# A change to a kernel

A Trainium2 kernel in Tile for eight cores. Each change is traced through the code before it is run; then its result is given, and at the end why.

## The inputs

From the reference program:

~~~python
D_MODEL = 2048
BATCH = 1
SEQ = 256
DEPTH = 2
N_META = 16
FNET_HEADS = 4
FNET_HEAD_DIM = D_MODEL // 8
FNET_WIDTH = FNET_HEADS * FNET_HEAD_DIM
CONV_HEADS = 4
CONV_HEAD_DIM = D_MODEL // 8
CONV_WIDTH = CONV_HEADS * CONV_HEAD_DIM
CONV_KERNEL = 31
SC_WIDTH = D_MODEL
SC_KERNEL = 3
D_FF = 4 * D_MODEL
N_EVEN = (DEPTH + 1) // 2
N_ODD = DEPTH // 2
AB_IN = FNET_WIDTH + 2 * CONV_WIDTH
AB_OUT = FNET_WIDTH + CONV_WIDTH
EPS = 1e-6
kernel_name = "hybrid_fnet_conformer_shortconv_encoder"
_drawn_inputs = setup_float32
def setup_float32(seed: int = 0) -> dict:
    key = jax.random.key(0)
    ks = jax.random.split(key, 20)
    nrm = jax.random.normal
    f32 = jnp.float32
    d = D_MODEL
    return {
        "x": nrm(ks[0], (BATCH, SEQ, d), f32),
        "meta_tokens": nrm(ks[1], (N_META, d), f32),
        "norm_mix_g": 1.0 + 0.02 * nrm(ks[2], (DEPTH, d), f32),
        "norm_mlp_g": 1.0 + 0.02 * nrm(ks[3], (DEPTH, d), f32),
        "norm_final_g": 1.0 + 0.02 * nrm(ks[4], (d,), f32),
        "ab_w_in": nrm(ks[5], (N_EVEN, d, AB_IN), f32) * d ** -0.5,
        "ab_w_out": nrm(ks[6], (N_EVEN, AB_OUT, d), f32) * AB_OUT ** -0.5,
        "ab_conv_w": nrm(ks[7], (N_EVEN, CONV_KERNEL, CONV_WIDTH), f32) * CONV_KERNEL ** -0.5,
        "ab_conv_b": 0.01 * nrm(ks[8], (N_EVEN, CONV_WIDTH), f32),
        "ab_ln_g": 1.0 + 0.02 * nrm(ks[9], (N_EVEN, CONV_WIDTH), f32),
        "ab_ln_b": 0.01 * nrm(ks[10], (N_EVEN, CONV_WIDTH), f32),
        "c_w_in": nrm(ks[11], (N_ODD, d, 3 * SC_WIDTH), f32) * d ** -0.5,
        "c_conv_w": nrm(ks[12], (N_ODD, SC_KERNEL, SC_WIDTH), f32) * SC_KERNEL ** -0.5,
        "c_w_out": nrm(ks[13], (N_ODD, SC_WIDTH, d), f32) * SC_WIDTH ** -0.5,
        "mlp_w1": nrm(ks[14], (DEPTH, d, D_FF), f32) * d ** -0.5,
        "mlp_w2": nrm(ks[15], (DEPTH, D_FF, d), f32) * D_FF ** -0.5,
    }
def setup_float32(seed=0):
    import zlib
    import numpy as np
    out = dict(_drawn_inputs(seed))
    spreads = {}
    factors = {'norm_final_g': 8.161,
     'ab_conv_b': 6.285,
     'ab_ln_g': 4.769,
     'ab_ln_b': 26.333,
     'norm_mlp_g': 4.056}
    for name, (base, spread) in spreads.items():
        noise = np.random.default_rng([zlib.crc32(name.encode()), seed]).standard_normal(out[name].shape)
        drawn = base * np.exp(spread * noise) if base else spread * noise
        out[name] = __import__('jax').numpy.asarray(drawn.astype(out[name].dtype))
    for name, factor in factors.items():
        out[name] = (out[name] * factor).astype(out[name].dtype)
    return out
def setup_inputs():
    return {k: jnp.asarray(v).astype(jnp.bfloat16) for k, v in setup_float32(0).items()}
~~~

## The kernel

This version passes the check below.

~~~python
import numpy as np
import ml_dtypes
from concourse import mybir, bass
BF = mybir.dt.bfloat16
F32 = mybir.dt.float32
ALU = mybir.AluOpType
ACT = mybir.ActivationFunctionType
AX = mybir.AxisListType
G8 = [list(range(8))]
D = 2048
L = 272
EPS = 1e-6
CS = [17, 16]
NA, NB = 136, 128
NT = NA + NB
def input_shard_spec():
    ax = ("core_a", "core_b", "hbm")
    return {
        "ab_conv_w": (None, None, ax),
        "ab_conv_b": (None, ax),
        "ab_ln_g": (None, ax),
        "ab_ln_b": (None, ax),
        "c_conv_w": (None, None, ax),
        "c_w_out": (None, ax, None),
        "mlp_w1": (None, None, ax),
        "mlp_w2": (None, ax, None),
    }
def _consts():
    nat_of_tile = np.concatenate([np.arange(16, 272), np.arange(0, 16)])
    slot = []
    for s in range(8):
        slot += [16 + 16 * s + i for i in range(16)] + [15 if s == 0 else 144]
    slot = np.array(slot + list(range(144, 272)))
    ang = 2 * np.pi * ((nat_of_tile[:, None] * slot[None, :]) % L) / L
    cl = np.cos(ang) / np.sqrt(L)
    sl = -np.sin(ang) / np.sqrt(L)
    dft = np.zeros((128, 3, 2, NT))
    for t in range(3):
        n = 128 if t < 2 else 16
        dft[:n, t, 0] = cl[t * 128:t * 128 + n]
        dft[:n, t, 1] = sl[t * 128:t * 128 + n]
    e = np.arange(256)
    a2 = 2 * np.pi * ((e[:, None] * e[None, :]) % 256) / 256
    cd = np.cos(a2) / 16
    sd = np.sin(a2) / 16
    core = np.zeros((8, 128, 514))
    msk = np.zeros((8, 8, 128))
    for r in range(8):
        h = r % 2
        rows = slice(h * 128, (h + 1) * 128)
        core[r, :, 0:256] = cd[rows]
        core[r, :, 256:512] = sd[rows]
        core[r, :, 512] = 1.0 if r == 0 else 0.0
        core[r, :, 513] = 0.0 if r == 0 else 1.0
        q = r // 2
        msk[r, 2 * q:2 * q + 2] = 1.0 / 256
    b = ml_dtypes.bfloat16
    return (dft.reshape(128, -1).astype(b), core.astype(b), msk.astype(np.float32), np.eye(128).astype(b))
def kernel(tc, ins, outs):
    nc = tc.nc
    dft_np, core_np, msk_np, id_np = _consts()
    dft_d = nc.inline_tensor(dft_np, name="k_dft")
    core_d = nc.inline_tensor(core_np, name="k_core")
    msk_d = nc.inline_tensor(msk_np, name="k_msk")
    id_d = nc.inline_tensor(id_np, name="k_id")
    pid = nc.partition_id()
    out = outs[0]
    V, S, P_ = nc.vector, nc.scalar, nc.gpsimd
    def mm(o, lhsT, rhs, start, stop):
        nc.tensor.matmul(o, lhsT, rhs, start=start, stop=stop)
    with tc.sbuf_pool(name="cst", bufs=1) as cst, \
         tc.sbuf_pool(name="wts", bufs=1) as wts, \
         tc.sbuf_pool(name="act", bufs=1) as act, \
         tc.sbuf_pool(name="rot", bufs=2) as rot, tc.sbuf_pool(name="one", bufs=1) as one, \
         tc.psum_pool(name="pm", bufs=6) as pm, \
         tc.psum_pool(name="psm", bufs=2) as psm, \
         tc.manual_schedule():
        x2 = ins["x"].rearrange("o t d -> (o t) d")
        ident = cst.tile([128, 128], BF, name="ident")
        nc.sync.dma_start(out=ident[:], in_=id_d[:, :])
        b0 = wts.tile([128, 2, D], BF, name="b0", tag="W1b0")
        b1 = wts.tile([128, 15, L], BF, name="b1", tag="W1b1")
        b2 = wts.tile([128, 2, D], BF, name="b2", tag="W1b2")
        b3 = wts.tile([128, L + 6 * NT + D], BF, name="b3", tag="W1b3")
        xn = b0
        xm = b2[0:16, 0, :]
        xo = b2[0:34, 1, :]
        xg = [b1[:, k, :] for k in range(15)] + [b3[:, 0:L]]
        dft = b3[:, L:L + 6 * NT].rearrange("p (a b c) -> p a b c", a=3, b=2)
        junk = b3[:, L + 6 * NT:]
        xsrc = x2.rearrange("(t p) d -> p t d", p=128)
        nc.sync.dma_start(out=xn[:, :, 0:1024], in_=xsrc[:, :, 0:1024])
        nc.sync.dma_start(out=xm, in_=ins["meta_tokens"][:, :])
        nc.sync.dma_start(out=xn[:, :, 1024:2048], in_=xsrc[:, :, 1024:2048])
        pe1 = cst.tile([63, 128], BF, name="pe1")
        pe2 = cst.tile([57, 128], BF, name="pe2")
        S.dma_start(out=pe1[0:32, :], in_=ins["norm_mix_g"].rearrange("l (k p) -> (l k) p", p=128))
        S.dma_start(out=pe1[32:63, :], in_=ins["ab_conv_w"].rearrange("o k c -> (o k) c"))
        P_.dma_start(out=pe2[0:32, :], in_=ins["norm_mlp_g"].rearrange("l (k p) -> (l k) p", p=128))
        P_.dma_start(out=pe2[32:48, :], in_=ins["norm_final_g"].rearrange("(k p) -> k p", p=128))
        P_.dma_start(out=pe2[48:49, :], in_=ins["ab_ln_g"][:, :])
        P_.dma_start(out=pe2[49:50, :], in_=ins["ab_ln_b"][:, :])
        P_.dma_start(out=pe2[50:56, :], in_=ins["c_conv_w"].rearrange("o t (h c) -> (o t h) c", c=128))
        P_.dma_start(out=pe2[56:57, :], in_=ins["ab_conv_b"][:, :])
        P_.dma_start(out=xo[0:16, :], in_=x2[bass.ds(pid * 16, 16), :])
        P_.dma_start(out=xo[16:32, :], in_=x2[bass.ds(pid * 16 + 128, 16), :])
        P_.dma_start(out=xo[32:33, :], in_=ins["meta_tokens"][15:16, :])
        P_.dma_start(out=xo[33:34, :], in_=x2[128:129, :])
        s0a = wts.tile([128, 2, 16, 128], BF, name="s0a", tag="S0a")
        s0b = wts.tile([128, 2, D], BF, name="s0b", tag="S0b")
        s0c = wts.tile([128, 2, D], BF, name="s0c", tag="S0c")
        win = [s0a[:, 0], s0a[:, 1], s0c[:, 0, :].rearrange("p (k c) -> p k c", k=16)]
        wof, woc = s0b, s0c[:, 1, :]
        wsrc = ins["ab_w_in"].rearrange("o (k p) c -> p (o k) c", p=128)
        wos = ins["ab_w_out"].rearrange("o r c -> (o r) c")
        for g in (2, 1, 0):
            nc.sync.dma_start(out=win[g], in_=wsrc[:, :, bass.ds(pid * 128 + g * 1024, 128)])
        nc.sync.dma_start(out=dft.rearrange("p a b c -> p (a b c)"), in_=dft_d[:, :])
        cored = cst.tile([128, 514], BF, name="cored")
        nc.sync.dma_start(out=cored[:], in_=core_d[bass.ds(pid, 1), :, :].rearrange("o p f -> (o p) f"))
        msk = cst.tile([8, 128], F32, name="msk")
        nc.sync.dma_start(out=msk[:], in_=msk_d[bass.ds(pid, 1), :, :].rearrange("o p f -> (o p) f"))
        for et in range(2):
            nc.sync.dma_start(out=wof[:, et, :], in_=wos[bass.ds((pid // 2) * 256 + et * 128, 128), :])
        nc.sync.dma_start(out=woc, in_=wos[bass.ds(pid * 128 + 1024, 128), :])
        def w1_src(l, c):
            return ins["mlp_w1"].rearrange("l (k p) c -> l p k c", p=128)[l][:, :, c * 256:(c + 1) * 256]
        def w2_src(l, c):
            return ins["mlp_w2"].rearrange("l (k p) c -> l p k c", p=128)[l][:, :, c * 512:(c + 1) * 512]
        def chunk(shape, name, tag, src, gate):
            t = wts.tile(shape, BF, name=name, tag=tag)
            if gate == "act":
                S.copy(t[0:1, 0, 0:1], one_b[:])
            elif gate is not None:
                gate.memset(t[0:1, 0, 0:1], 0.0)
            nc.sync.dma_start(out=t[:], in_=src)
            return t
        def w1c(l, c, tag, gate=None):
            return chunk([128, 16, 256], f"w1_{l}_{c}", f"{tag}{c}", w1_src(l, c), gate)
        def w2c(l, c, tag, gate=None):
            return chunk([128, 8, 512], f"w2_{l}_{c}", f"{tag}{c}", w2_src(l, c), gate)
        w1_0, w2_0, w1_1, w2_1 = [], [], [], []
        rcvb = [act.tile([128, 8, 272], BF, name=f"rcv{i}") for i in range(2)]
        hnb = {}
        def hn_buf(i):
            hnb[i] = act.tile([128, 8, 272], BF, name=f"hn{i}", tag=f"hn{i}")
            return hnb[i]
        misc = act.tile([128, 1088], F32, name="misc", tag="hn2")
        msc3 = act.tile([128, 1088], F32, name="msc3", tag="hn3")
        class Group:
            def __init__(self, sems, shared):
                self.cm = tc.collective(replica_groups=G8, shared_outs=shared, sems=sems)
                self.cx = self.cm.__enter__()
                self.i = 0
            def send(self, dst, src, **kw):
                sem = self.cx.sems[self.i]
                self.i += 1
                inc = self.cx.remote_dma_broadcast_einops(dst, src, remote_sem=sem, **kw)
                return lambda: self.cx.wait_inc(sem, inc, acquire=[dst])
            def close(self):
                self.cm.__exit__(None, None, None)
        def a2a(g, snd, dst):
            return g.send(dst, snd[:].rearrange("p s m c -> p s (m c)"), rearrange="R p S f -> S p R f")
        def allg(g, src, dst):
            return g.send(dst, src, repeat="R p f -> S p R f")
        def rows(g, src, dst):
            return g.send(dst, src, repeat="R p f -> S (R p) f")
        srf = [msc3[0:8, 260:520], msc3[0:8, 780:1036]]
        stf = [msc3[0:1, 0:260], msc3[0:1, 520:776]]
        hn_buf(0)
        hn_buf(1)
        CF = [272, 256]
        G = Group(8, [srf[0], srf[1], rcvb[0][:], rcvb[1][:, :, 0:256], hnb[0][:], hnb[1][:, :, 0:256]])
        ones_f = cst.tile([128, 128], F32, name="ones_f")
        V.memset(ones_f[:], 1.0)
        one_b = cst.tile([1, 1], BF, name="one_b")
        V.memset(one_b[:], 1.0)
        zero = cst.tile([128, 512], BF, name="zero")
        V.memset(zero[:], 0.0)
        def warm(n):
            for _ in range(n):
                p = psm.tile([128, 512], F32, name="pwarm", tag="sm")
                mm(p[:], zero[:, 0:128], zero[:], True, True)
        warm(8)
        ss = act.tile([128, 3], F32, name="ss")
        V.memset(ss[:], 1.0)
        dum = act.tile([1, 4], F32, name="dum")
        S.activation(out=dum[:, 0:1], in_=ones_f[0:1, 0:1], func=ACT.Sqrt)
        hc = act.tile([128, L + 30], BF, name="hc")
        P_.memset(hc[:, 0:15], 0.0)
        P_.memset(hc[:, L + 15:L + 30], 0.0)
        Pt = act.tile([128, 2, 258], BF, name="Pt")
        P_.memset(Pt[:, :, 257:258], 0.0)
        ident_f = cst.tile([128, 128], F32, name="ident_f")
        V.tensor_copy(ident_f[:], ident[:])
        prmT = cst.tile([128, 120], F32, name="prmT")
        def tpar(src, n, c0):
            pt = psm.tile([128, 64], BF, name="pt", tag="sm")
            nc.tensor.transpose(pt[:, 0:n], src[0:n, :], ident[0:n, 0:n])
            V.tensor_copy(prmT[:, c0:c0 + n], pt[:, 0:n])
        tpar(pe1, 63, 0)
        MIX, CW, MLPG, FIN, LG, LB, SCW, CB = 0, 32, 63, 95, 111, 112, 113, 119
        def gvec(c0):
            return prmT[:, c0:c0 + 16]
        dg = cst.tile([128, 31, 128], BF, name="dg")
        dg3 = cst.tile([128, 6, 128], BF, name="dg3")
        def diag(eng, o, col):
            eng.tensor_scalar(out=o, in0=ident[:], scalar1=prmT[:, col:col + 1], scalar2=None, op0=ALU.mult)
        for k in range(16, 31):
            diag(P_, dg[:, k, :], CW + k)
        rs0 = act.tile([128, 3], F32, name="rs0")
        def sumsq0(t):
            if t < 2:
                S.activation(out=junk, in_=xn[:, t, :], func=ACT.Square, accum_out=ss[:, t:t + 1])
            else:
                S.activation(out=junk[0:16, :], in_=xm, func=ACT.Square, accum_out=ss[0:16, 2:3])
        for k in range(16):
            p = pm.tile([128, L], BF, name="ptx", tag="mm")
            ks = slice(k * 128, (k + 1) * 128)
            nc.tensor.transpose(p[:, 0:16], xm[:, ks], ident[0:16, 0:16])
            nc.tensor.transpose(p[:, 16:144], xn[:, 0, ks], ident[:])
            nc.tensor.transpose(p[:, 144:272], xn[:, 1, ks], ident[:])
            V.tensor_scalar(out=xg[k], in0=p[:], scalar1=gvec(MIX)[:, k:k + 1], scalar2=None, op0=ALU.mult)
        for t in (2, 0, 1):
            sumsq0(t)
        for k in range(16):
            diag(V, dg[:, k, :], CW + k)
        V.tensor_scalar(out=rs0[:], in0=ss[:], scalar1=1.0 / D, scalar2=EPS, op0=ALU.mult, op1=ALU.add)
        S.activation(out=rs0[:], in_=rs0[:], func=ACT.Sqrt)
        S.activation(out=dum[:, 1:2], in_=dum[:, 0:1], func=ACT.Sigmoid)
        V.reciprocal(rs0[:], rs0[:])
        def proj(g):
            p = pm.tile([128, L], F32, name="pp", tag="mm")
            for k in range(16):
                mm(p[:], win[g][:, k, :], xg[k], k == 0, k == 15)
            return p
        pg = proj(2)
        pa = proj(1)
        rbc_p = psm.tile([128, L], F32, name="rbc_p", tag="sm")
        for t in range(3):
            n = 128 if t < 2 else 16
            c0 = (16 + 128 * t) if t < 2 else 0
            dr = one.tile([128, 128], F32, name="dr", tag=("sq", "t1", "t2")[t])
            V.tensor_scalar(out=dr[0:n, 0:n], in0=ident_f[0:n, 0:n], scalar1=rs0[0:n, t:t + 1], scalar2=None, op0=ALU.mult)
            mm(rbc_p[:, c0:c0 + n], ones_f[0:n, :], dr[0:n, 0:n], True, True)
        rbc = misc[:, 516:788]
        V.tensor_copy(rbc, rbc_p[:])
        gate = misc[:, 788:1060]
        V.tensor_tensor(out=gate, in0=pg[:], in1=rbc, op=ALU.mult)
        S.activation(out=gate, in_=gate, func=ACT.Sigmoid)
        S.activation(out=dum[:, 2:3], in_=dum[:, 1:2], func=ACT.Sqrt)
        V.tensor_tensor(out=gate, in0=gate, in1=rbc, op=ALU.mult)
        V.tensor_tensor(out=hc[:, 15:15 + L], in0=pa[:], in1=gate, op=ALU.mult)
        pu = proj(0)
        uT = act.tile([128, L], BF, name="uT")
        V.tensor_tensor(out=uT[:], in0=pu[:], in1=rbc, op=ALU.mult)
        NC = [130, 128]
        OFF = [15, 144]
        cc = [misc[:, 0:260].rearrange("p (a n) -> p a n", a=2), misc[:, 260:516].rearrange("p (a n) -> p a n", a=2)]
        pc = [None, None]
        def conv31(b, k0, k1):
            n = NC[b]
            if k0 == 0:
                pc[b] = pm.tile([128, n], F32, name="pc", tag="mm")
            for k in range(k0, k1):
                mm(pc[b][:], dg[:, k, :], hc[:, OFF[b] + k:OFF[b] + k + n], k == 0, k == 30)
        def conv_evac(b):
            S.activation(out=cc[b][:, 0, :], in_=pc[b][:], func=ACT.Identity, bias=prmT[:, CB:CB + 1])
            S.activation(out=cc[b][:, 1, :], in_=pc[b][:], func=ACT.Square, bias=prmT[:, CB:CB + 1])
        def ln_stat(b):
            pst = psm.tile([1, 2, NC[b]], F32, name="pst", tag="sm")
            mm(pst[:].rearrange("p a n -> p (a n)"), ones_f[:, 0:1], cc[b].rearrange("p a n -> p (a n)"), True, True)
            return pst
        def ln_send(b, pst):
            V.tensor_copy(stf[b], pst[:].rearrange("p a n -> p (a n)"))
            return rows(G, stf[b], srf[b])
        yb = act.tile([128, NT], BF, name="yb")
        lnv = [None, None]
        def table(f, i):
            S.activation(out=dum[:, (i + 1) % 4:(i + 1) % 4 + 1], in_=dum[:, i % 4:i % 4 + 1], func=f)
        def ln1(b):
            n = NC[b]
            pl = psm.tile([128, 2, n], F32, name="pl", tag="sm")
            mm(pl[:].rearrange("p a n -> p (a n)"), msk[:], srf[b], True, True)
            var = rot.tile([128, 130], F32, name="var")
            z = rot.tile([128, 130], F32, name="z")
            var, z = var[:, 0:n], z[:, 0:n]
            S.activation(out=var, in_=pl[:, 0, :], func=ACT.Square)
            V.tensor_tensor(out=var, in0=pl[:, 1, :], in1=var, op=ALU.subtract)
            V.tensor_scalar(out=var, in0=var, scalar1=0.0, scalar2=EPS, op0=ALU.max, op1=ALU.add)
            S.activation(out=var, in_=var, func=ACT.Sqrt)
            V.tensor_tensor(out=z, in0=cc[b][:, 0, :], in1=pl[:, 0, :], op=ALU.subtract)
            lnv[b] = (var, z)
        def ln2a(b):
            n = NC[b]
            var, z = lnv[b]
            V.reciprocal(var, var)
            V.tensor_tensor(out=z, in0=z, in1=var, op=ALU.mult)
            sg = rot.tile([128, 130], F32, name="sg")
            S.activation(out=sg[:, 0:n], in_=z, func=ACT.Sigmoid, scale=prmT[:, LG:LG + 1], bias=prmT[:, LB:LB + 1])
            V.tensor_scalar(out=z, in0=z, scalar1=prmT[:, LG:LG + 1], scalar2=prmT[:, LB:LB + 1], op0=ALU.mult, op1=ALU.add)
            lnv[b] = (sg, z)
        def ln2b(b):
            n = NC[b]
            sg, z = lnv[b]
            if b == 0:
                ya = yb[:, 0:NA].rearrange("p (s c) -> p s c", c=17)
                V.tensor_tensor(out=ya[:, :, 0:16], in0=z[:, 1:129].rearrange("p (s c) -> p s c", c=16), in1=sg[:, 1:129].rearrange("p (s c) -> p s c", c=16), op=ALU.mult)
                V.tensor_tensor(out=ya[:, 0:1, 16], in0=z[:, 0:1], in1=sg[:, 0:1], op=ALU.mult)
                V.tensor_tensor(out=ya[:, 1:8, 16], in0=z[:, 129:130].broadcast_to((128, 7)), in1=sg[:, 129:130].broadcast_to((128, 7)), op=ALU.mult)
            else:
                V.tensor_tensor(out=yb[:, NA:NT], in0=z, in1=sg[:, 0:n], op=ALU.mult)
        conv31(0, 0, 16)
        u = act.tile([128, 3, 128], BF, name="u")
        ptu = psm.tile([128, 3, 128], BF, name="ptu", tag="sm")
        nc.tensor.transpose(ptu[:, 0, :], uT[:, 16:144], ident[:])
        nc.tensor.transpose(ptu[:, 1, :], uT[:, 144:272], ident[:])
        nc.tensor.transpose(ptu[0:16, 2, :], uT[:, 0:16], ident[:])
        V.tensor_copy(u[:, 0:2, :], ptu[:, 0:2, :])
        V.tensor_copy(u[0:16, 2, :], ptu[0:16, 2, :])
        conv31(0, 16, 31)
        tpar(pe2, 57, 63)
        conv_evac(0)
        v = act.tile([128, 2, NT], BF, name="v")
        def vpart(j):
            pv = pm.tile([128, NT], F32, name="pv", tag="mm")
            for t in range(3):
                n = 128 if t < 2 else 16
                mm(pv[:], u[0:n, t, :], dft[0:n, t, j, :], t == 0, t == 2)
            S.copy(v[:, j, :], pv[:])
        vpart(0)
        wl = ln_send(0, ln_stat(0))
        wl()
        w1_0.append(w1c(0, 0, "W1", V))
        w1_0.append(w1c(0, 1, "W1"))
        vpart(1)
        h = [act.tile([128, 16, 17], F32, name="hA"), act.tile([128, 16, 16], F32, name="hB")]
        ex = act.tile([128, 16, 2], F32, name="ex")
        for kk in range(2):
            po = psm.tile([128, 8, 34], BF, name="po", tag="sm")
            for k in range(8):
                nc.tensor.transpose(po[:, k, :], xo[:, (kk * 8 + k) * 128:(kk * 8 + k + 1) * 128], ident[0:34, 0:34])
            ks = slice(kk * 8, kk * 8 + 8)
            V.tensor_copy(h[0][:, ks, 0:16], po[:, :, 0:16])
            V.tensor_copy(h[1][:, ks, :], po[:, :, 16:32])
            V.tensor_copy(ex[:, ks, :], po[:, :, 32:34])
        conv31(1, 0, 6)
        f = act.tile([128, 2, NT], BF, name="f")
        for et in range(2):
            pf = pm.tile([128, NT], F32, name="pf", tag="mm")
            for j in range(2):
                mm(pf[:], cored[:, j * 256 + et * 128:j * 256 + et * 128 + 128], v[:, j, :], j == 0, j == 1)
            S.copy(f[:, et, :], pf[:])
        ln1(0)
        table(ACT.Sigmoid, 2)
        conv31(1, 6, 31)
        ln2a(0)
        conv_evac(1)
        table(ACT.Sqrt, 3)
        ln2b(0)
        exs = act.tile([128, 2], F32, name="exs")
        def row_par(klhs, krhs, c, m0=0, m1=16, tag="snd", mid=None):
            n = 8 * c
            nm = m1 - m0
            snd = rot.tile([128, 8, nm, c], BF, name="snd", tag=tag)
            per = 512 // n
            m = m0
            while m < m1:
                q = min(per, m1 - m)
                p = pm.tile([128, 512], F32, name="prow", tag="mm")
                for j in range(q):
                    K = len(krhs)
                    for k in range(K):
                        mm(p[:, j * n:(j + 1) * n], klhs(k, m + j), krhs[k], k == 0, k == K - 1)
                S.copy(snd[:, :, m - m0:m - m0 + q, :].rearrange("p s m c -> p m s c"), p[:, 0:q * n].rearrange("p (m s c) -> p m s c", m=q, c=c))
                m += q
                if mid is not None and m >= 12:
                    mid()
                    mid = None
            return snd
        def reduce8(rcv, nk, c):
            F = nk * c
            t4 = one.tile([128, 4, 272], BF, name="t4", tag="t4")
            V.tensor_tensor(out=t4[:, :, 0:F], in0=rcv[:, 0:4, 0:F], in1=rcv[:, 4:8, 0:F], op=ALU.add)
            t2 = one.tile([128, 2, 272], BF, name="t2", tag="t2")
            V.tensor_tensor(out=t2[:, :, 0:F], in0=t4[:, 0:2, 0:F], in1=t4[:, 2:4, 0:F], op=ALU.add)
            t1 = one.tile([128, nk, c], F32, name="t1", tag="t1")
            V.tensor_tensor(out=t1[:].rearrange("p k c -> p (k c)"), in0=t2[:, 0, 0:F], in1=t2[:, 1, 0:F], op=ALU.add)
            return t1
        def bk(v_, nk, c):
            return v_.unsqueeze(1).broadcast_to((128, nk, c))
        def bc(v_, nk, c):
            return v_.unsqueeze(2).broadcast_to((128, nk, c))
        def chain(b, rcv, c, scale, gi):
            hv = h[b][:, :, 0:c]
            t1 = reduce8(rcv[:, :, 0:16 * c], 16, c)
            if scale is not None:
                V.tensor_tensor(out=t1[:], in0=t1[:], in1=bk(scale[:, 0:c], 16, c), op=ALU.mult)
            V.tensor_tensor(out=hv, in0=hv, in1=t1[:], op=ALU.add)
            hg = rot.tile([128, 16, c], BF, name="hg", tag="hg")
            V.tensor_tensor(out=hg[:], in0=hv, in1=bc(gvec(gi), 16, c), op=ALU.mult)
            return hg
        def sumsq(b, c):
            hv = h[b][:, :, 0:c]
            sq = one.tile([128, 16, c], F32, name="sq", tag="sq")
            V.tensor_tensor(out=sq[:], in0=hv, in1=hv, op=ALU.mult)
            sk = rot.tile([128, c], F32, name="sk", tag="sk")
            V.tensor_reduce(out=sk[:], in_=sq[:].rearrange("p k c -> p c k"), axis=AX.X, op=ALU.add)
            return sk
        def inv_ms(b, sk, c):
            ps = psm.tile([128, c], F32, name="pss", tag="sm")
            mm(ps[:], ones_f[:], sk[:], True, True)
            iv = rot.tile([128, c], F32, name="iv", tag=f"iv{b}")
            V.tensor_scalar(out=iv[:], in0=ps[:], scalar1=1.0 / D, scalar2=EPS, op0=ALU.mult, op1=ALU.add)
            V.reciprocal(iv[:], iv[:])
            return iv
        def root(b, iv, c):
            rt = rot.tile([128, c], F32, name="rt", tag=f"rt{b}")
            S.activation(out=rt[:], in_=iv[:], func=ACT.Sqrt)
            return rt
        def hnv(t):
            return lambda k, c, cc_: t[:, :, k * c:k * c + cc_]
        def hid_group(w1, hid, hn, c, m, q):
            n = 8 * c
            p = pm.tile([128, 512], F32, name="pw1", tag="mm")
            for j in range(q):
                w = w1[(m + j) // 2]
                o = ((m + j) % 2) * 128
                for k in range(16):
                    mm(p[:, j * n:(j + 1) * n], w[:, k, o:o + 128], hn(k, c, c), k == 0, k == 15)
            rl = rot.tile([128, 512], F32, name="rl", tag="rl")
            S.activation(out=rl[:, 0:q * n], in_=p[:, 0:q * n], func=ACT.Relu)
            S.activation(out=hid[:, m:m + q, :].rearrange("p m n -> p (m n)"), in_=rl[:, 0:q * n], func=ACT.Square)
        def mlp_up(w1, hn, c):
            n = 8 * c
            hid = rot.tile([128, 8, n], BF, name="hid", tag="hid")
            per = 512 // n
            m = 0
            while m < 8:
                q = min(per, 8 - m)
                hid_group(w1, hid, hn, c, m, q)
                m += q
            return hid
        def w2l(w2):
            return lambda k, m: w2[m // 4][:, k, (m % 4) * 128:(m % 4 + 1) * 128]
        GRP = [[(0, 3), (3, 6), (6, 8), (8, 11), (11, 14), (14, 16)], [(0, 4), (4, 8), (8, 12), (12, 16)]]
        def mo_fnet(b):
            n = 8 * CS[b]
            o = b * NA
            ps = []
            for m0, m1 in GRP[b]:
                p = pm.tile([128, 512], F32, name="pmo", tag="mm")
                for m in range(m0, m1):
                    j = m - m0
                    for k in range(2):
                        mm(p[:, j * n:(j + 1) * n], wof[:, k, m * 128:(m + 1) * 128], f[:, k, o:o + n], j == 0 and k == 0, False)
                ps.append(p)
            return ps
        def mo_conv(b, ps, snd, base, i0, i1):
            c = CS[b]
            n = 8 * c
            o = b * NA
            for i in range(i0, i1):
                m0, m1 = GRP[b][i]
                p = ps[i]
                q = m1 - m0
                for j in range(q):
                    mm(p[:, j * n:(j + 1) * n], woc[:, (m0 + j) * 128:(m0 + j + 1) * 128], yb[:, o:o + n], False, j == q - 1)
                dst = snd[:, :, m0 - base:m1 - base, :].rearrange("p s m c -> p m s c")
                src = p[:, 0:q * n].rearrange("p (m s c) -> p m s c", m=q, c=c)
                if i % 2 and b == 0:
                    V.tensor_copy(dst, src)
                else:
                    S.copy(dst, src)
        def halves(t):
            fl = t[:].rearrange("p r f -> p (r f)")
            return [fl[:, i * 1088:(i + 1) * 1088].rearrange("p (r f) -> p r f", r=8) for i in range(2)]
        rA, hA = halves(rcvb[0]), halves(hnb[0])
        ps = mo_fnet(0)
        wts_ = []
        for i in range(2):
            snd = rot.tile([128, 8, 8, 17], BF, name="sndh", tag="hid")
            mo_conv(0, ps, snd, i * 8, i * 3, i * 3 + 3)
            wts_.append(a2a(G, snd, rA[i]))
        ln_stat_b = ln_stat(1)
        wl = ln_send(1, ln_stat_b)
        V.tensor_copy(exs[:], cored[:, 512:514])
        V.tensor_scalar(out=h[0][:, :, 16], in0=ex[:, :, 0], scalar1=exs[:, 0:1], scalar2=None, op0=ALU.mult)
        V.scalar_tensor_tensor(out=h[0][:, :, 16], in0=ex[:, :, 1], scalar=exs[:, 1:2], in1=h[0][:, :, 16], op0=ALU.mult, op1=ALU.add)
        wts_[0]()
        wl()
        wts_[1]()
        def chain_half(i):
            hv = h[0][:, i * 8:i * 8 + 8, :]
            t1 = reduce8(rA[i], 8, 17)
            V.tensor_tensor(out=hv, in0=hv, in1=t1[:], op=ALU.add)
            hg = rot.tile([128, 8, 17], BF, name="hgh", tag="hg")
            V.tensor_tensor(out=hg[:], in0=hv, in1=bc(gvec(MLPG)[:, i * 8:i * 8 + 8], 8, 17), op=ALU.mult)
            return allg(G, hg[:].rearrange("p k c -> p (k c)"), hA[i])
        ps = mo_fnet(1)
        wg = [chain_half(0)]
        ln1(1)
        table(ACT.Sigmoid, 0)
        wg.append(chain_half(1))
        w1_0.append(w1c(0, 2, "W1", V))
        w1_0.append(w1c(0, 3, "W1"))
        for w in wg:
            w()
        ln2a(1)
        ln2b(1)
        table(ACT.Sqrt, 1)
        def moA(k, c, cc_):
            return hA[k // 8][:, :, (k % 8) * c:(k % 8) * c + cc_]
        hidA = rot.tile([128, 8, 136], BF, name="hid", tag="hid")
        hid_group(w1_0, hidA, moA, 17, 0, 3)
        sndB = rot.tile([128, 8, 16, 16], BF, name="snd", tag="snd")
        mo_conv(1, ps, sndB, 0, 0, 4)
        hid_group(w1_0, hidA, moA, 17, 3, 3)
        hid_group(w1_0, hidA, moA, 17, 6, 2)
        a2a(G, sndB, rcvb[1][:, :, 0:256])()
        hg = chain(1, rcvb[1], 16, None, MLPG)
        for c in range(4):
            w2_0.append(w2c(0, c, "W2", V if c == 0 else None))
        allg(G, hg[:].rearrange("p k c -> p (k c)"), hnb[1][:, :, 0:256])()
        G.close()
        csrc = ins["c_w_in"].rearrange("o (k p) c -> p (o k) c", p=128)
        def cin_load(g, tag, gate=None):
            return chunk([128, 16, 256], f"cin{g}", tag, csrc[:, :, bass.ds(pid * 256 + g * 2048, 256)], gate)
        cin = {}
        cin[1] = cin_load(1, "S0a")
        cin[2] = cin_load(2, "S0b")
        iv, rt, r2 = [None, None], [None, None], [None, None]
        sk = [sumsq(0, 17), sumsq(1, 16)]
        for b in range(2):
            iv[b] = inv_ms(b, sk[b], CS[b])
        for k in range(6):
            diag(V, dg3[:, k, :], SCW + k)
        hidB = mlp_up(w1_0, hnv(hnb[1]), 16)
        hn_buf(2)
        hn_buf(3)
        ra = [act.tile([128, 8, CS[b]], F32, name=f"ra{b}") for b in range(2)]
        G = Group(5, [rcvb[0][:, :, 0:272], rcvb[1][:, :, 0:256], hnb[2][:, :, 0:272], hnb[3][:, :, 0:256], ra[0][:]])
        snd = row_par(w2l(w2_0), [hidA[:, k, :] for k in range(8)], 17)
        a2a(G, snd, rcvb[0][:, :, 0:272])()
        cin[0] = cin_load(0, "S0c", "act")
        hg = chain(0, rcvb[0], 17, iv[0], MIX + 16)
        cout = chunk([128, 2, D], "cout", "CO", ins["c_w_out"].rearrange("o (k p) c -> p (o k) c", p=128), V)
        wt = allg(G, hg[:].rearrange("p k c -> p (k c)"), hnb[2][:, :, 0:272])
        skA = sumsq(0, 17)
        def mid():
            iv[0] = inv_ms(0, skA, 17)
            rt[0] = root(0, iv[0], 17)
        snd = row_par(w2l(w2_0), [hidB[:, k, :] for k in range(8)], 16)
        mid()
        wt()
        w1_1.append(w1c(1, 0, "W1b", "act"))
        wt = a2a(G, snd, rcvb[1][:, :, 0:256])
        wt2 = allg(G, iv[0][:], ra[0][:])
        wt()
        wt2()
        hn = [hnv(hnb[2]), hnv(hnb[3])]
        gb = act.tile([128, 2, 256], BF, name="gb")
        y1 = act.tile([128, 2, 256], BF, name="y1")
        def cin_half(b, between):
            c = CS[b]
            n = 8 * c
            pp = []
            for g in (1, 2):
                p = pm.tile([128, 2, n], F32, name="pcin", tag="mm")
                for j in range(2):
                    for k in range(16):
                        mm(p[:, j, :], cin[g][:, k, j * 128:(j + 1) * 128], hn[b](k, c, c), k == 0, k == 15)
                pp.append(p)
            tg = one.tile([128, 2, n], F32, name="tg", tag="tg")
            V.tensor_tensor(out=tg[:], in0=pp[0][:], in1=ra[b][:].rearrange("p r c -> p (r c)").unsqueeze(1).broadcast_to((128, 2, n)), op=ALU.mult)
            for j in range(2):
                V.tensor_tensor(out=Pt[:, j, 1 + b * 128:129 + b * 128].rearrange("p (r c) -> p r c", c=16),
                                in0=tg[:, j, :].rearrange("p (r c) -> p r c", c=c)[:, :, 0:16],
                                in1=pp[1][:, j, :].rearrange("p (r c) -> p r c", c=c)[:, :, 0:16], op=ALU.mult)
            if b == 0:
                V.tensor_tensor(out=Pt[:, :, 0:1], in0=tg[:, :, 16:17], in1=pp[1][:, :, 16:17], op=ALU.mult)
                V.tensor_tensor(out=Pt[:, :, 129:130], in0=tg[:, :, 33:34], in1=pp[1][:, :, 33:34], op=ALU.mult)
            between()
            p = pm.tile([128, 2, 128], F32, name="pgb", tag="mm")
            for j in range(2):
                for k in range(16):
                    mm(p[:, j, :], cin[0][:, k, j * 128:(j + 1) * 128], hn[b](k, c, 16), k == 0, k == 15)
            S.copy(gb[:, :, b * 128:(b + 1) * 128], p[:])
            p = pm.tile([128, 2, 128], F32, name="pcv", tag="mm")
            for j in range(2):
                for t in range(3):
                    mm(p[:, j, :], dg3[:, t * 2 + j, :], Pt[:, j, b * 128 + t:b * 128 + t + 128], t == 0, t == 2)
            V.tensor_tensor(out=y1[:, :, b * 128:(b + 1) * 128], in0=p[:], in1=gb[:, :, b * 128:(b + 1) * 128], op=ALU.mult)
            return row_par(lambda k, m: cout[:, k, m * 128:(m + 1) * 128], [y1[:, j, b * 128:(b + 1) * 128] for j in range(2)], 16)
        def m0b():
            hg = chain(1, rcvb[1], 16, iv[1], MIX + 16)
            allg(G, hg[:].rearrange("p k c -> p (k c)"), hnb[3][:, :, 0:256])()
            G.close()
        hn_buf(0)
        hn_buf(1)
        snd = cin_half(0, m0b)
        iv[1] = inv_ms(1, sumsq(1, 16), 16)
        rt[1] = root(1, iv[1], 16)
        G = Group(5, [rcvb[0][:, :, 0:256], rcvb[1][:, :, 0:256], hnb[0][:, :, 0:256], hnb[1][:, :, 0:256], ra[1][:]])
        wt = a2a(G, snd, rcvb[0][:, :, 0:256])
        w1_1.append(w1c(1, 1, "W1b", "act"))
        wt2 = allg(G, iv[1][:], ra[1][:])
        wt()
        wt2()
        hg = chain(0, rcvb[0], 16, rt[0], MLPG + 16)
        w1_1.append(w1c(1, 2, "W1b", V))
        allg(G, hg[:].rearrange("p k c -> p (k c)"), hnb[0][:, :, 0:256])()
        skA = sumsq(0, 16)
        snd = cin_half(1, lambda: None)
        w1_1.append(w1c(1, 3, "W1b", "act"))
        a2a(G, snd, rcvb[1][:, :, 0:256])()
        hg = chain(1, rcvb[1], 16, rt[1], MLPG + 16)
        for c in range(4):
            w2_1.append(w2c(1, c, "W1", V if c == 0 else None))
        allg(G, hg[:].rearrange("p k c -> p (k c)"), hnb[1][:, :, 0:256])()
        G.close()
        skB = sumsq(1, 16)
        hid = [None, None]
        hid[0] = mlp_up(w1_1, hnv(hnb[0]), 16)
        iv[0] = inv_ms(0, skA, 16)
        iv[1] = inv_ms(1, skB, 16)
        hid[1] = mlp_up(w1_1, hnv(hnb[1]), 16)
        ot = [hn_buf(2)[:].rearrange("p r f -> p (r f)")[:, 0:D], hn_buf(3)[:].rearrange("p r f -> p (r f)")[:, 0:D]]
        MB = 12
        r1 = rcvb[1][:].rearrange("p r f -> p (r f)")
        rB = [r1[:, 0:8 * MB * 16].rearrange("p (r f) -> p r f", r=8), r1[:, 8 * MB * 16:2048].rearrange("p (r f) -> p r f", r=8)]
        rfb = act.tile([128, 1], F32, name="rfb")
        G = Group(7, [rcvb[0][:, :, 0:256], r1[:, 0:2048], ot[0], ot[1], rfb[:]])
        def fchain(b, rcv, m0, m1, sk):
            nk = m1 - m0
            hv = h[b][:, m0:m1, 0:16]
            t1 = reduce8(rcv, nk, 16)
            V.tensor_tensor(out=t1[:], in0=t1[:], in1=bk(iv[b][:], nk, 16), op=ALU.mult)
            V.tensor_tensor(out=hv, in0=hv, in1=t1[:], op=ALU.add)
            sq = one.tile([128, nk, 16], F32, name="sq", tag="sq")
            S.activation(out=sq[:], in_=hv, func=ACT.Square)
            hg = rot.tile([128, nk, 16], BF, name="hg", tag="hg")
            V.tensor_tensor(out=hg[:], in0=hv, in1=bc(gvec(FIN)[:, m0:m1], nk, 16), op=ALU.mult)
            V.tensor_reduce(out=sk, in_=sq[:].rearrange("p k c -> p c k"), axis=AX.X, op=ALU.add)
            return hg
        def ftrans(hg, m0, m1):
            ps = []
            for q in range(m0, m1, 8):
                e = min(q + 8, m1)
                p = pm.tile([16, 8, 128], BF, name="pot", tag="mm")
                for k in range(q, e):
                    nc.tensor.transpose(p[:, k - q, :], hg[:, k - m0, :], ident[:])
                ps.append((p, q, e))
            return ps
        def raw(on, ps):
            for p, q, e in ps:
                S.copy(on[:, q * 128:e * 128], p[:, 0:e - q, :].rearrange("p k t -> p (k t)"))
        def rms(sks):
            ps = psm.tile([16, 1], F32, name="psf", tag="sm")
            for i, sk in enumerate(sks):
                mm(ps[:], sk, ones_f[:, 0:1], i == 0, i == len(sks) - 1)
            rf = rot.tile([16, 1], F32, name="rf", tag="rf")
            V.tensor_scalar(out=rf[:], in0=ps[:], scalar1=1.0 / D, scalar2=EPS, op0=ALU.mult, op1=ALU.add)
            S.activation(out=rf[:], in_=rf[:], func=ACT.Sqrt)
            V.reciprocal(rf[:], rf[:])
            return rf
        skf = act.tile([128, 3, 16], F32, name="skf")
        on = []
        krhs = [[hid[b][:, k, :] for k in range(8)] for b in range(2)]
        snd = row_par(w2l(w2_1), krhs[0], 16)
        a2a(G, snd, rcvb[0][:, :, 0:256])()
        hg = fchain(0, rcvb[0], 0, 16, skf[:, 0, :])
        snd = row_par(w2l(w2_1), krhs[1], 16, 0, MB)
        wB0 = a2a(G, snd, rB[0])
        ps = ftrans(hg, 0, 16)
        rf = rms([skf[:, 0, :]])
        onA = rot.tile([16, D], BF, name="on", tag="snd")
        V.tensor_scalar(out=onA[:, 0:1024], in0=ps[0][0][:].rearrange("p k t -> p (k t)"), scalar1=rf[:], scalar2=None, op0=ALU.mult)
        S.activation(out=onA[:, 1024:D], in_=ps[1][0][:].rearrange("p k t -> p (k t)"), func=ACT.Copy, scale=rf[:])
        snd = row_par(w2l(w2_1), krhs[1], 16, MB, 16)
        wA = rows(G, onA[:], ot[0])
        wB0()
        wB1 = a2a(G, snd, rB[1])
        hg = fchain(1, rB[0], 0, MB, skf[:, 1, :])
        ps = ftrans(hg, 0, MB)
        onB = rot.tile([16, D], BF, name="onB", tag="snd")
        raw(onB, ps)
        wA()
        nc.sync.dma_start(out=out[0, 0:128, :], in_=ot[0])
        MD = MB * 128
        wB0 = rows(G, onB[:, 0:MD], ot[1][:, 0:MD])
        wB1()
        hg = fchain(1, rB[1], MB, 16, skf[:, 2, :])
        ps = ftrans(hg, MB, 16)
        raw(onB, ps)
        wB1 = rows(G, onB[:, MD:D], ot[1][:, MD:D])
        rf = rms([skf[:, 1, :], skf[:, 2, :]])
        wr = rows(G, rf[:], rfb[:])
        wB0()
        wB1()
        wr()
        oB = [rot.tile([128, MD], BF, name="oB0", tag="snd"), rot.tile([128, D - MD], BF, name="oB1", tag="hid")]
        V.tensor_scalar(out=oB[0][:], in0=ot[1][:, 0:MD], scalar1=rfb[:], scalar2=None, op0=ALU.mult)
        S.activation(out=oB[1][:], in_=ot[1][:, MD:D], func=ACT.Copy, scale=rfb[:])
        nc.sync.dma_start(out=out[0, 128:256, 0:MD], in_=oB[0][:])
        S.dma_start(out=out[0, 128:256, MD:D], in_=oB[1][:])
        G.close()
~~~

## The check

Each version is built for the chip and then run in the instruction-level simulator with its race detector on. The run must end, and the outputs must be finite and agree with the reference within bounds. A version can fail by a data race, a semaphore race, a deadlock, NaN or inf, wrong values, a read of memory that it has not written, or a refusal by the build. The simulator fills memory that was never written with NaN and refuses most reads of bytes that still belong to an earlier tile. Tile gives a tile its slot at its first write; tiles of one tag take their slots in the order in which the code first writes them, while other ready work may be reordered; a deadlock over slots is found when the kernel is built.

## Change 1, to the kernel above

~~~diff
--- before.py
+++ after.py
@@ -120,9 +120,11 @@
         nc.sync.dma_start(out=cored[:], in_=core_d[bass.ds(pid, 1), :, :].rearrange("o p f -> (o p) f"))
         msk = cst.tile([8, 128], F32, name="msk")
         nc.sync.dma_start(out=msk[:], in_=msk_d[bass.ds(pid, 1), :, :].rearrange("o p f -> (o p) f"))
-        for et in range(2):
-            nc.sync.dma_start(out=wof[:, et, :], in_=wos[bass.ds((pid // 2) * 256 + et * 128, 128), :])
-        nc.sync.dma_start(out=woc, in_=wos[bass.ds(pid * 128 + 1024, 128), :])
+        def wo_load():
+            V.memset(wof[0:1, 1, 0:1], 0.0)
+            nc.sync.dma_start(out=wof[:, 1, :], in_=wos[bass.ds((pid // 2) * 256 + 128, 128), :])
+            nc.sync.dma_start(out=woc, in_=wos[bass.ds(pid * 128 + 1024, 128), :])
+        nc.sync.dma_start(out=wof[:, 0, :], in_=wos[bass.ds((pid // 2) * 256, 128), :])
         def w1_src(l, c):
             return ins["mlp_w1"].rearrange("l (k p) c -> l p k c", p=128)[l][:, :, c * 256:(c + 1) * 256]
         def w2_src(l, c):
@@ -181,7 +183,7 @@
             for _ in range(n):
                 p = psm.tile([128, 512], F32, name="pwarm", tag="sm")
                 mm(p[:], zero[:, 0:128], zero[:], True, True)
-        warm(8)
+        warm(10)
         ss = act.tile([128, 3], F32, name="ss")
         V.memset(ss[:], 1.0)
         dum = act.tile([1, 4], F32, name="dum")
@@ -217,13 +219,15 @@
         for k in range(16):
             p = pm.tile([128, L], BF, name="ptx", tag="mm")
             ks = slice(k * 128, (k + 1) * 128)
-            nc.tensor.transpose(p[:, 0:16], xm[:, ks], ident[0:16, 0:16])
             nc.tensor.transpose(p[:, 16:144], xn[:, 0, ks], ident[:])
             nc.tensor.transpose(p[:, 144:272], xn[:, 1, ks], ident[:])
+            nc.tensor.transpose(p[:, 0:16], xm[:, ks], ident[0:16, 0:16])
             V.tensor_scalar(out=xg[k], in0=p[:], scalar1=gvec(MIX)[:, k:k + 1], scalar2=None, op0=ALU.mult)
+            w = psm.tile([128, 512], F32, name="pwarm", tag="sm")
+            mm(w[:, 0:128], zero[:, 0:128], zero[:, 0:128], True, True)
         for t in (2, 0, 1):
             sumsq0(t)
-        for k in range(16):
+        for k in range(8):
             diag(V, dg[:, k, :], CW + k)
         V.tensor_scalar(out=rs0[:], in0=ss[:], scalar1=1.0 / D, scalar2=EPS, op0=ALU.mult, op1=ALU.add)
         S.activation(out=rs0[:], in_=rs0[:], func=ACT.Sqrt)
@@ -235,7 +239,6 @@
                 mm(p[:], win[g][:, k, :], xg[k], k == 0, k == 15)
             return p
         pg = proj(2)
-        pa = proj(1)
         rbc_p = psm.tile([128, L], F32, name="rbc_p", tag="sm")
         for t in range(3):
             n = 128 if t < 2 else 16
@@ -243,17 +246,17 @@
             dr = one.tile([128, 128], F32, name="dr", tag=("sq", "t1", "t2")[t])
             V.tensor_scalar(out=dr[0:n, 0:n], in0=ident_f[0:n, 0:n], scalar1=rs0[0:n, t:t + 1], scalar2=None, op0=ALU.mult)
             mm(rbc_p[:, c0:c0 + n], ones_f[0:n, :], dr[0:n, 0:n], True, True)
+        pa = proj(1)
         rbc = misc[:, 516:788]
         V.tensor_copy(rbc, rbc_p[:])
         gate = misc[:, 788:1060]
         V.tensor_tensor(out=gate, in0=pg[:], in1=rbc, op=ALU.mult)
         S.activation(out=gate, in_=gate, func=ACT.Sigmoid)
         S.activation(out=dum[:, 2:3], in_=dum[:, 1:2], func=ACT.Sqrt)
+        for k in range(8, 16):
+            diag(V, dg[:, k, :], CW + k)
         V.tensor_tensor(out=gate, in0=gate, in1=rbc, op=ALU.mult)
         V.tensor_tensor(out=hc[:, 15:15 + L], in0=pa[:], in1=gate, op=ALU.mult)
-        pu = proj(0)
-        uT = act.tile([128, L], BF, name="uT")
-        V.tensor_tensor(out=uT[:], in0=pu[:], in1=rbc, op=ALU.mult)
         NC = [130, 128]
         OFF = [15, 144]
         cc = [misc[:, 0:260].rearrange("p (a n) -> p a n", a=2), misc[:, 260:516].rearrange("p (a n) -> p a n", a=2)]
@@ -310,33 +313,19 @@
                 V.tensor_tensor(out=ya[:, 1:8, 16], in0=z[:, 129:130].broadcast_to((128, 7)), in1=sg[:, 129:130].broadcast_to((128, 7)), op=ALU.mult)
             else:
                 V.tensor_tensor(out=yb[:, NA:NT], in0=z, in1=sg[:, 0:n], op=ALU.mult)
-        conv31(0, 0, 16)
-        u = act.tile([128, 3, 128], BF, name="u")
-        ptu = psm.tile([128, 3, 128], BF, name="ptu", tag="sm")
-        nc.tensor.transpose(ptu[:, 0, :], uT[:, 16:144], ident[:])
-        nc.tensor.transpose(ptu[:, 1, :], uT[:, 144:272], ident[:])
-        nc.tensor.transpose(ptu[0:16, 2, :], uT[:, 0:16], ident[:])
-        V.tensor_copy(u[:, 0:2, :], ptu[:, 0:2, :])
-        V.tensor_copy(u[0:16, 2, :], ptu[0:16, 2, :])
-        conv31(0, 16, 31)
+        conv31(0, 0, 31)
+        conv_evac(0)
         tpar(pe2, 57, 63)
-        conv_evac(0)
-        v = act.tile([128, 2, NT], BF, name="v")
-        def vpart(j):
-            pv = pm.tile([128, NT], F32, name="pv", tag="mm")
-            for t in range(3):
-                n = 128 if t < 2 else 16
-                mm(pv[:], u[0:n, t, :], dft[0:n, t, j, :], t == 0, t == 2)
-            S.copy(v[:, j, :], pv[:])
-        vpart(0)
+        conv31(1, 0, 8)
         wl = ln_send(0, ln_stat(0))
-        wl()
-        w1_0.append(w1c(0, 0, "W1", V))
-        w1_0.append(w1c(0, 1, "W1"))
-        vpart(1)
+        wo_load()
+        uT = act.tile([128, L], BF, name="uT")
+        pu = proj(0)
+        V.tensor_tensor(out=uT[:], in0=pu[:], in1=rbc, op=ALU.mult)
         h = [act.tile([128, 16, 17], F32, name="hA"), act.tile([128, 16, 16], F32, name="hB")]
         ex = act.tile([128, 16, 2], F32, name="ex")
-        for kk in range(2):
+        exs = act.tile([128, 2], F32, name="exs")
+        def resid(kk):
             po = psm.tile([128, 8, 34], BF, name="po", tag="sm")
             for k in range(8):
                 nc.tensor.transpose(po[:, k, :], xo[:, (kk * 8 + k) * 128:(kk * 8 + k + 1) * 128], ident[0:34, 0:34])
@@ -344,21 +333,43 @@
             V.tensor_copy(h[0][:, ks, 0:16], po[:, :, 0:16])
             V.tensor_copy(h[1][:, ks, :], po[:, :, 16:32])
             V.tensor_copy(ex[:, ks, :], po[:, :, 32:34])
-        conv31(1, 0, 6)
+        u = act.tile([128, 3, 128], BF, name="u")
+        v = act.tile([128, 2, NT], BF, name="v")
         f = act.tile([128, 2, NT], BF, name="f")
+        def utr():
+            ptu = psm.tile([128, 3, 128], BF, name="ptu", tag="sm")
+            nc.tensor.transpose(ptu[:, 0, :], uT[:, 16:144], ident[:])
+            nc.tensor.transpose(ptu[:, 1, :], uT[:, 144:272], ident[:])
+            nc.tensor.transpose(ptu[0:16, 2, :], uT[:, 0:16], ident[:])
+            V.tensor_copy(u[:, 0:2, :], ptu[:, 0:2, :])
+            V.tensor_copy(u[0:16, 2, :], ptu[0:16, 2, :])
+        def vpart(j):
+            pv = pm.tile([128, NT], F32, name="pv", tag="mm")
+            for t in range(3):
+                n = 128 if t < 2 else 16
+                mm(pv[:], u[0:n, t, :], dft[0:n, t, j, :], t == 0, t == 2)
+            V.tensor_copy(v[:, j, :], pv[:])
+        wl()
+        ln1(0)
+        w1_0.append(w1c(0, 0, "W1", V))
+        table(ACT.Sigmoid, 2)
+        conv31(1, 8, 24)
+        utr()
+        resid(0)
+        conv31(1, 24, 31)
+        ln2a(0)
+        vpart(0)
+        vpart(1)
+        conv_evac(1)
+        table(ACT.Sqrt, 3)
+        ln2b(0)
+        wlb = ln_send(1, ln_stat(1))
         for et in range(2):
             pf = pm.tile([128, NT], F32, name="pf", tag="mm")
             for j in range(2):
                 mm(pf[:], cored[:, j * 256 + et * 128:j * 256 + et * 128 + 128], v[:, j, :], j == 0, j == 1)
             S.copy(f[:, et, :], pf[:])
-        ln1(0)
-        table(ACT.Sigmoid, 2)
-        conv31(1, 6, 31)
-        ln2a(0)
-        conv_evac(1)
-        table(ACT.Sqrt, 3)
-        ln2b(0)
-        exs = act.tile([128, 2], F32, name="exs")
+        resid(1)
         def row_par(klhs, krhs, c, m0=0, m1=16, tag="snd", mid=None):
             n = 8 * c
             nm = m1 - m0
@@ -482,13 +493,11 @@
             snd = rot.tile([128, 8, 8, 17], BF, name="sndh", tag="hid")
             mo_conv(0, ps, snd, i * 8, i * 3, i * 3 + 3)
             wts_.append(a2a(G, snd, rA[i]))
-        ln_stat_b = ln_stat(1)
-        wl = ln_send(1, ln_stat_b)
         V.tensor_copy(exs[:], cored[:, 512:514])
         V.tensor_scalar(out=h[0][:, :, 16], in0=ex[:, :, 0], scalar1=exs[:, 0:1], scalar2=None, op0=ALU.mult)
         V.scalar_tensor_tensor(out=h[0][:, :, 16], in0=ex[:, :, 1], scalar=exs[:, 1:2], in1=h[0][:, :, 16], op0=ALU.mult, op1=ALU.add)
+        wlb()
         wts_[0]()
-        wl()
         wts_[1]()
         def chain_half(i):
             hv = h[0][:, i * 8:i * 8 + 8, :]
@@ -497,32 +506,38 @@
             hg = rot.tile([128, 8, 17], BF, name="hgh", tag="hg")
             V.tensor_tensor(out=hg[:], in0=hv, in1=bc(gvec(MLPG)[:, i * 8:i * 8 + 8], 8, 17), op=ALU.mult)
             return allg(G, hg[:].rearrange("p k c -> p (k c)"), hA[i])
-        ps = mo_fnet(1)
-        wg = [chain_half(0)]
         ln1(1)
         table(ACT.Sigmoid, 0)
+        wg = [chain_half(0)]
+        ps = mo_fnet(1)
+        ln2a(1)
         wg.append(chain_half(1))
-        w1_0.append(w1c(0, 2, "W1", V))
+        w1_0.append(w1c(0, 1, "W1", V))
+        w1_0.append(w1c(0, 2, "W1"))
         w1_0.append(w1c(0, 3, "W1"))
+        ln2b(1)
+        table(ACT.Sqrt, 1)
+        sndB = rot.tile([128, 8, 16, 16], BF, name="snd", tag="snd")
+        mo_conv(1, ps, sndB, 0, 0, 4)
         for w in wg:
             w()
-        ln2a(1)
-        ln2b(1)
-        table(ACT.Sqrt, 1)
+        wt = a2a(G, sndB, rcvb[1][:, :, 0:256])
         def moA(k, c, cc_):
             return hA[k // 8][:, :, (k % 8) * c:(k % 8) * c + cc_]
         hidA = rot.tile([128, 8, 136], BF, name="hid", tag="hid")
-        hid_group(w1_0, hidA, moA, 17, 0, 3)
-        sndB = rot.tile([128, 8, 16, 16], BF, name="snd", tag="snd")
-        mo_conv(1, ps, sndB, 0, 0, 4)
-        hid_group(w1_0, hidA, moA, 17, 3, 3)
-        hid_group(w1_0, hidA, moA, 17, 6, 2)
-        a2a(G, sndB, rcvb[1][:, :, 0:256])()
+        hidB = rot.tile([128, 8, 128], BF, name="hid", tag="hid")
+        hid_group(w1_0, hidA, moA, 17, 0, 2)
+        hid_group(w1_0, hidA, moA, 17, 2, 2)
+        wt()
         hg = chain(1, rcvb[1], 16, None, MLPG)
         for c in range(4):
             w2_0.append(w2c(0, c, "W2", V if c == 0 else None))
         allg(G, hg[:].rearrange("p k c -> p (k c)"), hnb[1][:, :, 0:256])()
         G.close()
+        hid_group(w1_0, hidB, hnv(hnb[1]), 16, 0, 4)
+        hid_group(w1_0, hidA, moA, 17, 4, 2)
+        hid_group(w1_0, hidA, moA, 17, 6, 2)
+        hid_group(w1_0, hidB, hnv(hnb[1]), 16, 4, 4)
         csrc = ins["c_w_in"].rearrange("o (k p) c -> p (o k) c", p=128)
         def cin_load(g, tag, gate=None):
             return chunk([128, 16, 256], f"cin{g}", tag, csrc[:, :, bass.ds(pid * 256 + g * 2048, 256)], gate)
@@ -535,7 +550,6 @@
             iv[b] = inv_ms(b, sk[b], CS[b])
         for k in range(6):
             diag(V, dg3[:, k, :], SCW + k)
-        hidB = mlp_up(w1_0, hnv(hnb[1]), 16)
         hn_buf(2)
         hn_buf(3)
         ra = [act.tile([128, 8, CS[b]], F32, name=f"ra{b}") for b in range(2)]
~~~

### Trace

1. Hunks in order.
 - `wo_load()` defers the loads of `wof[:, 1, :]` (s0b) and `woc` (s0c, second half). It puts a one-element `V.memset` on s0b first.
 - `warm(8)` becomes `warm(10)`, on tag "sm".
 - The transposes in the `ptx` loop are reordered, with one `pwarm` matmul per trip on "sm".
 - The V diag loop is split into 0..7 and 8..15.
 - `pa = proj(1)` moves behind the `rbc_p` matmuls.
 - `pu`/`uT` move to after `wo_load()`.
 - The convolution section is rewritten: `conv31(0, 0, 31)`, `conv_evac(0)`, `tpar(pe2, 57, 63)`, `conv31(1, 0, 8)`, then `utr`, `resid` and `vpart` as functions. `exs` moves up.
 - The send of statistics for half 1 moves before the `f` matmuls, as `wlb`.
 - `ln1(1)`, `ln2a(1)` and `ln2b(1)` are interleaved with `chain_half`.
 - The loads of `w1_0` chunks 1..3 are regrouped, `mo_conv(1)` goes before the `wg` waits, and `hidA`/`hidB` are computed in six groups.

2. Deferred output weights. Who writes `wof[:, 1, :]` and `woc` before `mo_fnet(0)` and `mo_conv(0)`? `wo_load()` is called after `ln_send(0, ...)`, well before `ps = mo_fnet(0)`. The memset element and the DMA overlap within one tile, so Tile orders them. `woc` is `s0c[:, 1, :]`, while `win[2]` is `s0c[:, 0, :]`, so the bytes are disjoint. The row offset `(pid // 2) * 256 + 128` equals the old et=1 value. Both loads precede their readers.

3. `ptx` loop. In trip 0 the columns 16:144, 144:272 and 0:16 are written, then V reads all 272. All runs are even and 4-byte aligned in bf16, which is the form the Trainium skill calls safe for a PE transpose, and a transpose overwrites. Trips 7 and 15 are alike. `w` takes a "sm" slot (2 slots) and is never read. Its operands are `zero[:, 0:128]`, set by `V.memset(zero[:], 0.0)`. No cycle arises, since each `pwarm` is free once its matmul ends.

4. Diagonals. `dg` 0..7 and 8..15 come from V, 16..30 from P_, all traced before `conv31(0, 0, 31)`. Their columns `CW + k` run 32..62, which `tpar(pe1, 63, 0)` writes (0..62). That range is complete.

5. `rbc` is now read later by `uT`. It sits in `misc[:, 516:788]`; `cc` covers 0:516 and `gate` 788:1060. Nothing overwrites it before `hn_buf(2)`'s tile is written. `xg` lives in tags W1b1 and W1b3, whose next tiles belong to `w1_1`, far later. The moved read is intact.

6. `conv_evac(0)`. It reads `bias=prmT[:, CB:CB + 1]` with `CB` = 119. Who writes column 119 of the [128, 120] tile `prmT`? `tpar(src, n, c0)` writes `prmT[:, c0:c0 + n]`. `tpar(pe1, 63, 0)` gives columns 0..62. `tpar(pe2, 57, 63)` gives 63..119, and its last row, pe2 row 56, is `ab_conv_b`. These are the only two writers of `prmT`.

7. The order of the new text is `conv31(0, 0, 31)`, `conv_evac(0)`, then the context line `tpar(pe2, 57, 63)`. The old text had `tpar(pe2, 57, 63)` first and `conv_evac(0)` after. Could another order rescue it? The block runs under `tc.manual_schedule()`, and Tile derives dependencies from the traced order: the ACT read precedes the V write, so that pair is a write-after-read, and V's copy waits for ACT. No edge makes ACT wait for the copy. Both activations (Identity into `cc[0][:, 0, :]`, Square into `cc[0][:, 1, :]`) thus take column 119 before anything has written it. `prmT` is in pool `cst` with bufs=1 under its own name, so no earlier tile supplied these bytes. They hold the NaN fill.

8. Effect if the run went on: ACTIVATE computes `func(scale * in + bias)`, so NaN bias on all 128 partitions makes all 130 columns of both `cc[0]` planes NaN. Those go through `ln_stat(0)` and the send into every core's `srf[0]`. `conv_evac(1)` comes after `tpar`, so half 1 has its bias.

9. Group semaphores. Sends in the first group are now: ln 0, ln 1, two `a2a` halves, two `chain_half` gathers, the `a2a` of `sndB`, the `allg` of half 1. That is 8, matching `Group(8, ...)`. Each returned wait is called once: `wl`, `wlb`, `wts_` twice, `wg` twice, `wt`, and the last at once.

10. PSUM "mm" slots. `pc[1]` stays open across `pu`, `pv` and `pv`. With `pg` and `pa` already read by V, at most about four of six slots are live. `mo_fnet(0)` takes six, and the `pf` tiles have been copied by S before. `mo_fnet(1)` takes four and is emptied by `mo_conv(1)` before any `hid_group`. No slot cycle shows.

11. Weights for `hid_group`. Groups (0,2) and (2,2) of `hidA` use chunks 0 and 1; `hidB` (0,4) uses 0 and 1; `hidA` (4,2) and (6,2) use 2 and 3; `hidB` (4,4) uses 2 and 3. Widths are 2×136 = 272 and 4×128 = 512, within a bank. All eight rows of each are filled before `row_par`. Tag "hid" follows `sndh`, `sndh`, `hidA`, `hidB` over two slots, as those sends are waited on earlier.

12. Weighing. The read in step 7 is certain on every schedule and is met early, before any exchange. Its nature is a read of bytes of `prmT` that nothing has written; the NaN it carries is the consequence, so a NaN report is the nearest alternative. The forecast is a failure by an unwritten read at `conv_evac(0)`.

Verdict before the run: it reads memory that it has not written, or goes out of bounds (chance of passing: 3 in 100).

### Result

The version read memory that it had not written, or went out of bounds.

~~~text
concourse.bass_interp.WorkerFailure: Worker process crashed during simulation: 1 (exit code 1), 2 (exit code 1), 3 (exit code 1), 4 (exit code 1), 5 (exit code 1), 6 (exit code 1), 7 (exit code 1), 8 (exit code 1)
Worker 1 raised RuntimeError: Attempt to read data for sbuf tensor prmT_205 (id: 32) accessed memory that's uninitialized
(The other workers' errors are in this exception's `raised`, and on stderr.)
~~~

## Trying a fix

Steps 6 and 7 found this fault. The refused sbuf tensor `prmT_205` in the message is their tile `prmT`: `conv_evac(0)` takes bias column 119 before `tpar(pe2, 57, 63)` fills columns 63 to 119. The repair must put that write first.

~~~diff
--- before.py
+++ after.py
@@ -315,6 +315,6 @@
                 V.tensor_tensor(out=yb[:, NA:NT], in0=z, in1=sg[:, 0:n], op=ALU.mult)
         conv31(0, 0, 31)
+        tpar(pe2, 57, 63)
         conv_evac(0)
-        tpar(pe2, 57, 63)
         conv31(1, 0, 8)
         wl = ln_send(0, ln_stat(0))
~~~

With the transpose and its copy traced first, both activations of `conv_evac(0)` depend on a written column 119. The swap adds no tile: `pt` still takes one of two "sm" slots and V frees it. The remaining risk is a fault that the early stop hid, in the deferred output weights or the regrouped exchanges. The first group still makes eight sends for eight semaphores, and the PSUM tiles stay within their slots, so a pass is likely. Chance of passing: 90 in 100.

The patched version passed the check.

The pass confirms that moving `tpar(pe2, 57, 63)` ahead of `conv_evac(0)` closes the fault, and no second fault showed in the simulator; the patched version was not run on a chip. The patch cures the fault, because the read now follows its write. It gives up only the start of `conv_evac(0)` ahead of that transpose and copy. Placing `tpar(pe2, 57, 63)` before `conv31(0, 0, 31)` would give the same edge.

## Why change 1 failed

The deciding rule is that a read must follow the write of its bytes. It comes from the check's text, and Tile makes the edge only when the write is traced first. Before the change, `tpar(pe2, 57, 63)` stood directly before `conv_evac(0)` and gave that edge. The output on a chip would be harmed too: ACT would add whatever SBUF held as the convolution bias, since the Trainium skill's ScalarE page has ACTIVATE compute `func(scale * in + bias)` (not run).

The trace in hindsight. Steps 6 and 7 decided the case, and they hold. Step 8's spread of NaN was not run, because the simulator stopped at the read. The pass of the patched version bears out, for the simulator, the doubts closed in steps 2, 3, 5, 9, 10 and 11, since it keeps all those lines, though no run tested any of them alone. Step 11's reason for the "hid" slots is false: a send's declared wait covers only the receive buffer in `acquire=[dst]`, not the `sndh` tile it sends from; that the slots can be reused still holds.

To carry over. When a change swaps calls around a helper that fills part of a shared parameter tile, work out which columns each call writes and check that every column a call reads is written by an earlier line, whether the change moved the reader or the writer.
